# A change to a kernel

A Trainium2 kernel in raw Bass. Each change is traced through the code before it is run; then its result is given, and at the end why.

## The inputs

From the reference program:

~~~python
D_MODEL = 1024
BATCH = 1
SEQ = 1024
DEPTH = 1
CHUNK = 64
D_MIX = D_MODEL
M_HEADS = 4
M_WIDTH = D_MIX // 2
M_HEAD_DIM = M_WIDTH // M_HEADS
CONV_K = 4
A_HEADS = 4
A_WIDTH = D_MIX - M_WIDTH
A_VDIM = A_WIDTH // A_HEADS
A_QKDIM = A_VDIM // 2
D_IN = 4 * M_WIDTH + 2 * M_HEADS + 3 * A_WIDTH
N_BUCKETS = 32
MAX_DISTANCE = 128
Q_BLOCK = 128
N_EXPERTS = 32
TOP_K = 4
D_FF = D_MODEL
SWIGLU_LIMIT = 7.0
SWIGLU_ALPHA = 1.702
EXPERT_BLOCK = 128
EPS = 1e-5
kernel_name = "hybrid_mlstm_diffattn_moe_block"
_drawn_inputs = setup_inputs
def setup_inputs(seed: int = 0) -> dict:
    key = jax.random.key(seed)
    ks = jax.random.split(key, 24)
    f32 = jnp.float32
    nrm = lambda k, s, sc: jax.random.normal(k, s, f32) * sc
    gate_b = jnp.concatenate([
        nrm(ks[5], (DEPTH, M_HEADS), 0.1),
        3.0 + 3.0 * jax.random.uniform(ks[6], (DEPTH, M_HEADS), f32)], axis=-1)
    return {
        "x": jax.random.normal(ks[0], (BATCH, SEQ, D_MODEL), f32),
        "rel_bias": nrm(ks[1], (N_BUCKETS, A_HEADS), 0.5),
        "norm1_g": 1.0 + nrm(ks[2], (DEPTH, D_MODEL), 0.02),
        "w_in": nrm(ks[3], (DEPTH, D_MODEL, D_IN), D_MODEL ** -0.5),
        "conv_w": nrm(ks[4], (DEPTH, CONV_K, 2 * M_WIDTH), CONV_K ** -0.5),
        "conv_b": nrm(ks[7], (DEPTH, 2 * M_WIDTH), 0.01),
        "gate_b": gate_b,
        "mlstm_norm_g": 1.0 + nrm(ks[8], (DEPTH, M_WIDTH), 0.02),
        "lam_q1": nrm(ks[9], (DEPTH, A_QKDIM), 0.1),
        "lam_k1": nrm(ks[10], (DEPTH, A_QKDIM), 0.1),
        "lam_q2": nrm(ks[11], (DEPTH, A_QKDIM), 0.1),
        "lam_k2": nrm(ks[12], (DEPTH, A_QKDIM), 0.1),
        "diff_norm_g": 1.0 + nrm(ks[13], (DEPTH, A_VDIM), 0.02),
        "w_out": nrm(ks[14], (DEPTH, D_MIX, D_MODEL), D_MIX ** -0.5),
        "norm2_g": 1.0 + nrm(ks[15], (DEPTH, D_MODEL), 0.02),
        "router_w": nrm(ks[16], (DEPTH, D_MODEL, N_EXPERTS), D_MODEL ** -0.5),
        "router_b": nrm(ks[17], (DEPTH, N_EXPERTS), 0.01),
        "w_gu": nrm(ks[18], (DEPTH, N_EXPERTS, D_MODEL, 2 * D_FF), D_MODEL ** -0.5),
        "b_gu": nrm(ks[19], (DEPTH, N_EXPERTS, 2 * D_FF), 0.01),
        "w_down": nrm(ks[20], (DEPTH, N_EXPERTS, D_FF, D_MODEL), D_FF ** -0.5),
        "b_down": nrm(ks[21], (DEPTH, N_EXPERTS, D_MODEL), 0.01),
        "final_g": 1.0 + nrm(ks[22], (D_MODEL,), 0.02),
    }
def setup_inputs(seed=0):
    import zlib
    import numpy as np
    out = dict(_drawn_inputs(seed))
    spreads = {}
    factors = {'conv_b': 3.311, 'lam_k1': 4.294, 'b_gu': 8.0, 'b_down': 8.0, 'final_g': 2.824}
    for name, (base, spread) in spreads.items():
        noise = np.random.default_rng([zlib.crc32(name.encode()), seed]).standard_normal(out[name].shape)
        drawn = base * np.exp(spread * noise) if base else spread * noise
        out[name] = __import__('jax').numpy.asarray(drawn.astype(out[name].dtype))
    for name, factor in factors.items():
        out[name] = (out[name] * factor).astype(out[name].dtype)
    return out
~~~

## The kernel

This version passes the check below. Parts that the changes do not touch are left out, as marked.

~~~python
from contextlib import ExitStack
import numpy as np
import concourse.bass as bass
from concourse import mybir
F32 = mybir.dt.float32
F32R = mybir.dt.float32r
I32 = mybir.dt.int32
U32 = mybir.dt.uint32
ACT = mybir.ActivationFunctionType
ALU = mybir.AluOpType
X = mybir.AxisListType.X
P = 128
SEQ = 1024
D_MODEL = 1024
NT = SEQ // P
KT = D_MODEL // P
HEADS = 4
HD = 128
QKD = 64
CONV_K = 4
N_BUCKETS = 32
MAX_DISTANCE = 128
CHUNK = 64
N_REL = 3 * P - 1
# ... lines 25 to 28 left out
N_EXPERTS = 32
TOP_K = 4
D_FF = 1024
LIMIT = 7.0
ALPHA = 1.702
HEAD_CHAIN = 200
ds = bass.ds
class Steps:
    def __init__(self, sem, per=1, credit=0):
        self.sem, self.per, self.credit = sem, per, credit
    def at(self, turn, k):
        return turn * self.per + (self.credit + k)
class Chain:
    def __init__(self, per=0):
        self.per, self.base, self.n = per, 0, 0
    def turn(self, i):
        self.base, self.n = i * self.per, 0
    def next(self):
        self.n += 1
        return self.base + self.n
# ... lines 49 to 80 left out
    at, n = {}, 0
    for k, v in c.items():
        at[k] = (n, n + v.shape[1])
# ... lines 84 to 90 left out
def setup(nc, k):
# ... lines 92 to 115 left out
    with ExitStack() as c:
        table = c.enter_context(nc.sbuf_tensor("table", [N_BUCKETS, HEADS], F32))
        tabs = c.enter_context(nc.sbuf_tensor("tabs", [N_BUCKETS, HEADS, P], F32))
        rows = c.enter_context(nc.sbuf_tensor("rows", [P, HEADS, N_REL], F32))
# ... lines 120 to 154 left out
        def _(dve):
# ... lines 156 to 174 left out
            dve.tensor_copy(k.far[:, :], rows[:, :, 0]).then_inc(setup_chain, 1)
# ... lines 176 to 180 left out
            for h in range(HEADS):
                dve.tensor_tensor(k.near[:, h, P:], k.near[:, h, P:], k.c["chunk"], ALU.add).then_inc(setup_chain, 1)
                dve.wait_ge(setup_chain, step.next())
def norm_and_turn(nc, k):
    S = k.steps
    HALF = NT // 2
    x_loaded = [S(f"tile_loaded{t}", 16) for t in range(NT)]
# ... lines 188 to 195 stand in the diff
    low = S("u_low", NT)
    with ExitStack() as c:
        sb = lambda n, s, d=F32: c.enter_context(nc.sbuf_tensor(n, s, d))
        xt = sb("xt", [P, NT, D_MODEL])
# ... lines 200 to 212 left out
        def _(act):
            def root_means(g):
# ... lines 215 to 222 left out
                nc.scalar.activation(ms[:, at], ssq[:, at], ACT.Sqrt, scale=1.0 / D_MODEL,
                                     bias=k.eps[:, 0:1]).then_inc(mean_eps.sem, 1)
# ... lines 225 to 230 left out
        def _(dve):
            def scale(g):
# ... lines 233 to 266 left out
def token_projections(nc, k):
    S = k.steps
    GROUPS = 3
    HALF = HEADS * HD // 2
# ... lines 271 to 273 left out
    made = S("tok_made", 2 * NT, credit=1)
# ... lines 275 to 288 left out
    with ExitStack() as c:
        sb = lambda n, s, d=F32: c.enter_context(nc.sbuf_tensor(n, s, d))
        raw = [sb(f"wt_raw{p}", [P, KT, HALF]) for p in range(2)]
        wh = [sb(f"wt_h{p}", [P, KT, HALF], F32R) for p in range(2)]
        wl = [sb(f"wt_l{p}", [P, KT, HALF], F32R) for p in range(2)]
# ... lines 294 to 305 left out
        acc = [c.enter_context(nc.psum_tensor(f"acc{n}", [P, HEADS, HD], F32)) for n in range(4)]
# ... lines 307 to 465 left out
def heads(nc, k):
    S = k.steps
# ... lines 468 to 494 left out
    mean_eps = S("head_mean", 2)
    rstd_ready = S("head_rstd", 2)
# ... lines 497 to 504 left out
    ASCALE = float(QKD) ** -0.5
    with ExitStack() as c:
        sb = lambda n, s, d=F32: c.enter_context(nc.sbuf_tensor(n, s, d))
        raw = [sb(f"wc_raw{p}", [P, KT, P]) for p in range(2)]
        wh = [sb(f"wc_h{p}", [P, KT, P], F32R) for p in range(2)]
        wl = [sb(f"wc_l{p}", [P, KT, P], F32R) for p in range(2)]
# ... lines 511 to 536 left out
        big = [c.enter_context(nc.psum_tensor(f"big{p}", [P, SEQ], F32)) for p in range(2)]
# ... lines 538 to 625 left out
                    pe.transpose(k_ps, kT[:, at], k.c["ident"]).then_inc(sk.sem, 1)
# ... lines 627 to 734 left out
        def _(dve):
# ... lines 736 to 740 left out
            with dve.Fori(0, HEADS) as h:
# ... lines 742 to 747 left out
                def conv(j):
# ... lines 749 to 755 left out
                    for n in range(1, CONV_K):
                        ins = dve.scalar_tensor_tensor(out=cy[:, :], in0=src[:, n:n + SEQ], scalar=w(n),
# ... lines 758 to 771 left out
                for t in range(NT):
                    ins = dve.scalar_tensor_tensor(out=ee[:, t, :], in0=big[0][:, t * P:(t + 1) * P],
# ... lines 774 to 875 left out
class Kit:
    def __init__(self, nc, ctx, d, const_at):
        self.nc, self.ctx, self.d, self.const_at = nc, ctx, d, const_at
        self.passed = self.sem("waits_passed")
    def sb(self, name, shape, dt=F32):
        return self.ctx.enter_context(self.nc.sbuf_tensor(name, shape, dt))
    def sem(self, name):
        return self.ctx.enter_context(self.nc.semaphore(name))
    def steps(self, name, per=1, credit=0):
        return Steps(self.sem(name), per, credit)
def front(nc, k):
# ... lines 887 to 889 left out
    with ExitStack() as c:
        sb = lambda n, s, d=F32: c.enter_context(nc.sbuf_tensor(n, s, d))
# ... lines 892 to 899 left out
        norm_and_turn(nc, k)
        k.tok = sb("tok", [P, NT, 3, HEADS, VW])
# ... lines 902 to 915 stand in the diff
    w_loaded = [S(f"wo_loaded{n}", 16) for n in range(KT // 2)]
    small_loaded = S("route_tables_loaded", 16)
# ... lines 918 to 924 stand in the diff
    m_high = S("mix_high", 2, credit=2)
    m_low = S("mix_low", 2, credit=2)
    o_made = S("out_made", 2, credit=2)
    h_ready = S("h_ready", 2, credit=2)
    squares = S("h_squares", 2)
    root = S("h_root", 2)
    rstd_ready = S("h_rstd", 2, credit=2)
# ... lines 932 to 940 left out
    earlier = S("earlier", 2)
# ... lines 942 to 948 left out
    items = k.sem("items_chain")
# ... lines 950 to 952 left out
    with ExitStack() as c:
        sb = lambda n, s, d=F32: c.enter_context(nc.sbuf_tensor(n, s, d))
# ... lines 955 to 958 left out
        wh = sb("wo_h", [P, KT, D_MODEL], F32R)
        wl = sb("wo_l", [P, KT, D_MODEL], F32R)
# ... lines 961 to 963 left out
        blank = sb("blank", [P, 4 * P], I32)
        zrow = sb("zrow", [P, D_MODEL])
        two = range(2)
# ... lines 967 to 982 left out
        mask = sb("mask", [P, N_EXPERTS])
        macc = sb("macc", [P, N_EXPERTS])
        base = sb("base", [P, 1, N_EXPERTS])
        sf = sb("sf", [P, TOP_K])
# ... lines 987 to 993 stand in the diff
        t_ps = ps("t_ps", [P, KT, P])
        l_ps = ps("l_ps", [P, 512])
        r_ps = ps("r_ps", [P, 512])
        block = c.enter_context(nc.Block())
        E = N_EXPERTS
        def is_last(i):
            return isinstance(i, int) and i == LAST
        def first(i, p):
# ... lines 1002 to 1008 left out
        def _(sp):
# ... lines 1010 to 1014 left out
            def load_x(i, p):
                sp.dma_start(ht[p][:, :], x_tiles[ds(2 * i + p, 1)].rearrange("o p d -> (o p) d")).then_inc(x_loaded[p].sem, 16)
# ... lines 1017 to 1025 left out
            sp.dma_start(rb[:, :], k.d["router_b"].partition_broadcast(P)).then_inc(small_loaded.sem, 16)
            for q in range(2):
                for n in range(3):
# ... lines 1029 to 1036 stand in the diff
                for p in two:
                    if not is_last(i):
# ... lines 1039 to 1042 left out
                    sp.dma_start(k.h_dram[at, :], ht[p][:, :]).then_inc(stored[p].sem, 16)
                    sp.dma_start(k.u2_dram[at, :], ut[p][:, :]).then_inc(stored[p].sem, 16)
# ... lines 1045 to 1061 left out
        def _(act):
# ... lines 1063 to 1068 left out
            def mean_square(i, p):
# ... lines 1070 to 1076 left out
                nc.scalar.activation(sm[p][:, 1:2], sm[p][:, 0:1], ACT.Sqrt, scale=1.0 / D_MODEL,
                                     bias=k.eps[:, 0:1]).then_inc(root.sem, 1)
# ... lines 1079 to 1154 left out
        def _(dve):
# ... lines 1156 to 1189 left out
            def pair(i):
                step.turn(i)
                for p in two:
# ... lines 1193 to 1209 left out
                    for n in range(TOP_K):
                        ins = dve.tensor_scalar(oh[:, n, :], k.c["expert"], f8[:, n:n + 1], None, ALU.is_equal)
# ... lines 1212 to 1221 left out
                    for n in range(TOP_K):
                        dve.tensor_scalar(pair_of[p][:, n, 1:2].bitcast(F32), e4[:, n:n + 1], es[:, 1:2], None, ALU.mult)
                        ins = dve.tensor_copy(pair_of[p][:, n, 0:1], tokf[:, :])
# ... lines 1225 to 1229 left out
            for n in range(KT):
                dve.wait_ge(w_high.sem, w_high.at(n, 1))
                dve.tensor_tensor(wl[:, n, :], raw(n), wh[:, n, :], ALU.subtract).then_inc(w_low.sem, 1)
# ... lines 1233 to 1239 left out
            made = Chain()
            dve.memset(it[:, :], 1.0).then_inc(items, 1)
            dve.wait_ge(items, made.next())
# ... lines 1243 to 1253 stand in the diff
            dve.tensor_copy(iv[:, 3 * ITEMS:], it[:, 4:5]).then_inc(items, 1)
            dve.wait_ge(items, made.next())
            dve.wait_ge(item_mm, 2)
            dve.tensor_copy(it[:, 6:7], r_ps[0:E, 0:1]).then_inc(items, 1)
            dve.wait_ge(items, made.next())
            dve.tensor_tensor(it[:, 7:8], it[:, 6:7], it[:, 4:5], ALU.subtract).then_inc(items, 1)
            dve.wait_ge(items, made.next())
            index = k.c["index"][0:E, :]
            a, b, r = iw[:, 0:ITEMS], iw[:, ITEMS:2 * ITEMS], iw[:, 2 * ITEMS:]
            v = [iv[:, n * ITEMS:(n + 1) * ITEMS] for n in range(3)]
            dve.tensor_scalar(a, index, it[:, 7:8], None, ALU.is_ge).then_inc(items, 1)
            dve.wait_ge(items, made.next())
            dve.tensor_scalar(b, index, it[:, 6:7], None, ALU.is_lt).then_inc(items, 1)
# ... lines 1267 to 1273 stand in the diff
            dve.tensor_scalar(it[:, 5:6], k.c["self"][0:E, :], float(SEQ), None, ALU.mult).then_inc(items, 1)
            dve.wait_ge(items, made.next())
            dve.tensor_scalar(b, r, it[:, 5:6], None, ALU.add).then_inc(items, 1)
            dve.wait_ge(items, made.next())
            dve.tensor_tensor(v[1], b, a, ALU.mult).then_inc(items, 1)
# ... lines 1279 to 1287 stand in the diff
            dve.tensor_copy(k.items[:, :], l_ps[0:1, 0:3 * ITEMS + 1]).then_inc(items, 1)
            dve.wait_ge(items, made.next())
# ... lines 1290 to 1295 stand in the diff
                if n:
                    pool.wait_ge(b_parts.sem, b_parts.at(0, n))
                pool.tensor_copy(k.bias[hi, n * 1024:(n + 1) * 1024], b_raw[n][hi, :])
                pool.tensor_copy(b_hi[lo, :], b_raw[n][lo, :]).then_inc(b_high.sem, 1)
                pool.wait_ge(b_high.sem, b_high.at(0, n + 1))
# ... lines 1301 to 1307 stand in the diff
                    pool.sem_inc(k.passed, 1)
                    for n in range(TOP_K):
                        pool.indirect_dma_start(
                            out=k.slot_table, out_offset=bass.IndirectOffsetOnAxis(ap=si[p][:, n:n + 1].bitcast(U32), axis=0),
                            in_=pair_of[p][:, n, :], in_offset=None).then_inc(scattered[p].sem, 16)
                    pool.wait_ge(scattered[p].sem, scattered[p].at(i, 64))
                    pool.sem_inc(pairs_sent.sem, 1)
# ... lines 1315 to 1342 stand in the diff
        ps = lambda n, s: c.enter_context(nc.psum_tensor(n, s, F32))
        bias, raw = k.bias, k.raw
# ... lines 1345 to 1367 stand in the diff
            steps = l_split_pool if on_pool else l_split
            before = sum((c in POOL_CHUNKS) == on_pool for c in range(own + 1))
            return steps.sem, steps.at(i, turns * steps.per + before)
        @block.sync
        def _(sp):
            def chunk(i, e, ch):
                sp.wait_ge(*low_done(i, ch - RAW))
                sp.dma_start(raw[ch % RAW][:, :, :], k.d["w_experts"][ds(e, 1), ch % CH].rearrange("o p k n -> (o p) k n")
                             ).then_inc(raw_loaded[ch % RAW].sem, 16)
            items = count(sp)
            with sp.Fori(0, items) as i:
# ... lines 1379 to 1381 left out
                e = sp.value_load(k.items[0:1, ds(i + 1, 1)], min_val=0, max_val=N_EXPERTS - 1)
                for ch in range(CH, CH + RAW):
                    chunk(i, e, ch)
            for s in range(RAW):
# ... lines 1386 to 1404 stand in the diff
                               ALU.subtract).then_inc(l_split_pool.sem, 1)
# ... lines 1406 to 1443 stand in the diff
                with eng.If(both > 0):
                    body(i, 2)
                with eng.Else():
                    body(i, 1)
# ... lines 1448 to 1459 stand in the diff
                for b in range(blocks):
                    for n in range(2):
                        last = pe.transpose(a_ps[:, b, n, :], av[g % 2][:, b, n * P:(n + 1) * P], k.c["ident"])
                last.then_inc(act_turned.sem, 1)
            def products(i, ch, blocks):
                g, half = GROUP_OF[ch], HALF_OF[ch]
                if half == 0:
                    if g < 2:
                        pe.wait_ge(y_read.sem, y_read.at(i, g - 1))
# ... lines 1469 to 1485 stand in the diff
                pe.wait_ge(sel_ready.sem, sel_ready.at(i, 1))
                for ch in range(8):
                    products(i, ch, blocks)
                    if ch >= 3 and ch % 2 == 1:
# ... lines 1490 to 1493 left out
                products(i, 9, blocks)
                turn_act(i, 3, blocks)
                turn_x(i, 1)
                pe.wait_ge(a_low.sem, a_low.at(i, 4))
# ... lines 1498 to 1509 stand in the diff
            def high(i, ch):
                act.wait_ge(raw_loaded[ch % RAW].sem, raw_loaded[ch % RAW].at(i, 16 * (ch // RAW + 1)))
# ... lines 1512 to 1520 stand in the diff
                nc.scalar.activation(sg[:, 0:blocks, :], tg[:, 0:blocks, :], ACT.Sigmoid,
                                     scale=ALPHA).then_inc(sig_ready.sem, 1)
            def high_act(i, g, blocks):
# ... lines 1524 to 1544 stand in the diff
                        high_act(i, g, blocks)
                high_x(i, 0)
                high_act(i, 3, blocks)
                high_x(i, 1)
                high(i, CH)
                high(i, CH + 1)
# ... lines 1551 to 1597 stand in the diff
                    low(i, 2 * g + 4)
                    swiglu(i, g, blocks)
                    low(i, 2 * g + 5)
                    if g < 3:
                        low_act(i, g, blocks)
                low_x(i, 0)
                low_act(i, 3, blocks)
# ... lines 1605 to 1623 stand in the diff
        sb = lambda n, s, d=F32: c.enter_context(nc.sbuf_tensor(n, s, d))
        fg = sb("fg", [P, D_MODEL])
        ht = sb("h_all", [P, NT, D_MODEL])
        ot = sb("out_all", [P, NT, D_MODEL])
# ... lines 1628 to 1630 left out
        block = c.enter_context(nc.Block())
        @block.sync
        def _(sp):
            for t in range(NT):
# ... lines 1635 to 1641 stand in the diff
        def _(act):
            for g in range(2):
                for t in range(g * HALF, (g + 1) * HALF):
                    act.wait_ge(h_loaded[t].sem, h_loaded[t].at(1, 16))
                    nc.scalar.activation(ot[:, t, :], ht[:, t, :], ACT.Square, accum_out=ssq[:, t:t + 1]).then_inc(squares.sem, 1)
                act.wait_ge(squares.sem, squares.at(1, (g + 1) * HALF))
                at = slice(g * HALF, (g + 1) * HALF)
                nc.scalar.activation(rms[:, at], ssq[:, at], ACT.Sqrt, scale=1.0 / D_MODEL,
                                     bias=k.eps[:, 0:1]).then_inc(root.sem, 1)
        @block.vector
        def _(dve):
            dve.wait_ge(g_loaded.sem, g_loaded.at(0, 16))
            for g in range(2):
                at = slice(g * HALF, (g + 1) * HALF)
                dve.wait_ge(root.sem, root.at(1, g + 1))
                dve.reciprocal(rstd[:, at], rms[:, at]).then_inc(rstd_ready.sem, 1)
                dve.wait_ge(rstd_ready.sem, rstd_ready.at(1, g + 1))
                for t in range(g * HALF, (g + 1) * HALF):
# ... lines 1660 to 1672 stand in the diff
    final_norm(nc, k, out)
def lay_out(inputs):
# ... lines 1675 to 1688 left out
    half = lambda w: w.reshape(N_EXPERTS, 2, KT // 2, P, -1).transpose(1, 0, 3, 2, 4)
# ... lines 1690 to 1729 left out
~~~

## The check

Each version is built for the chip and then run in the instruction-level simulator with its race detector on. The run must end, and the outputs must be finite and agree with the reference within bounds. A version can fail by a data race, a semaphore race, a deadlock, NaN or inf, wrong values, a read of memory that it has not written, or a refusal by the build. The simulator fills memory that was never written with NaN and refuses most reads of bytes that still belong to an earlier tile. The race detector takes semaphore waits and drains, with what follows from them, as order. Queue order serves between TensorE's matmuls and transposes, except in the row-tile case below; on another engine it does not order a compute instruction's write after an earlier compute instruction's read, whatever the distance. It also counts as data races, when nothing orders them, two engines on one PSUM bank and 32-partition quadrant, reads included; two matmuls from different row tiles of one tiling mode into one bank and quadrant; and two Pool instructions in which different Q7 cores both read or both write the same 16 partitions, the cores being counted from each operand's start partition. A wait on an engine's compute instruction covers its earlier compute instructions. Most reads of SBUF or PSUM bytes last written under another tensor's name are refused, padding included.

## Change 1, to the kernel above

~~~diff
--- before.py
+++ after.py
@@ -188,8 +188,8 @@
     squares = S("squares", NT)
     mean_eps = S("mean_eps", 2)
     rstd_ready = S("rstd_ready", 2)
-    k.norm_steps = x_loaded, squares, mean_eps, rstd_ready
     scaled = S("x_scaled", NT)
+    k.norm_steps = x_loaded, squares, mean_eps, rstd_ready, scaled
     x_turned = S("x_turned", NT)
     weighted = S("u_weighted", NT)
     high = S("u_high", NT)
@@ -902,14 +902,16 @@
         token_projections(nc, k)
         heads(nc, k)
 ITEMS = 64
-ROUND = 2 * P
+HALF_ROWS = P // 2
+SPARE = 2 * P
+MOST = SEQ // P
 CH = 12
 RAW = 6
 PARTS = 4
 GROUP_OF = (0, 0, 1, 1, 2, 2, 3, 3, 4, 5, 4, 5)
 LAST_CHUNK = (1, 3, 5, 7, 10, 11)
 HALF_OF = (0, 1, 0, 1, 0, 1, 0, 1, 0, 0, 1, 1)
-POOL_CHUNKS = (11,)
+POOL_CHUNKS = (5, 11)
 def mix_and_route(nc, k):
     S = k.steps
     x_tiles = k.d["x"].rearrange("(t p) d -> t p d", p=P)
@@ -918,7 +920,7 @@
     w_high = S("wo_high", 1)
     w_low = S("wo_low", 1)
     blanks = S("blanks_made", 1)
-    blank_stored = S("blanks_stored", 16)
+    blank_stored = S("blanks_stored", 32)
     rows_stored = S("unused_rows_zeroed", 16)
     loaded = [S(f"mix_loaded{p}", 16) for p in range(2)]
     x_loaded = [S(f"residual_loaded{p}", 16) for p in range(2)]
@@ -987,7 +989,7 @@
         si = [sb(f"si{p}", [P, TOP_K], I32) for p in two]
         tokf = sb("tokf", [P, 1])
         pair_of = [sb(f"pair{p}", [P, TOP_K, 2], I32) for p in two]
-        it = sb("it", [N_EXPERTS, 8])
+        it = sb("it", [N_EXPERTS, 16])
         iv = sb("iv", [N_EXPERTS, 3 * ITEMS + 1])
         iw = sb("iw", [N_EXPERTS, 3 * ITEMS])
         o_ps = [ps(f"o_ps{p}", [P, D_MODEL]) for p in two]
@@ -1029,8 +1031,9 @@
                     sp.dma_start(b_raw[n][q * N_EXPERTS:(q + 1) * N_EXPERTS, :],
                                  k.d["b_experts"].rearrange("e g n -> e (g n)")[:, n * 1024:(n + 1) * 1024]).then_inc(b_loaded.sem, 16)
             sp.wait_ge(blanks.sem, blanks.at(0, 2))
-            sp.dma_start(k.slot_table.rearrange("(p n) o -> p (n o)", p=P), blank[:, :]).then_inc(blank_stored.sem, 16)
-            for n in range(ROUND // P):
+            sp.dma_start(k.slot_table[0:N_EXPERTS * SEQ].rearrange("(p n) o -> p (n o)", p=P), blank[:, :]).then_inc(blank_stored.sem, 16)
+            sp.dma_start(k.slot_table[N_EXPERTS * SEQ:].rearrange("(p n) o -> p (n o)", p=16), blank[0:16, 0:8]).then_inc(blank_stored.sem, 16)
+            for n in range(SPARE // P):
                 for rows in (k.h_dram, k.u2_dram):
                     sp.dma_start(rows[SEQ + n * P:SEQ + (n + 1) * P, :], zrow[:, :]).then_inc(rows_stored.sem, 16)
             def pair(i):
@@ -1243,11 +1246,11 @@
             dve.wait_ge(item_mm, 1)
             dve.tensor_copy(it[:, 0:1], l_ps[0:E, 0:1]).then_inc(items, 1)
             dve.wait_ge(items, made.next())
-            for n in range(1, 4):
-                ins = dve.tensor_scalar(it[:, n:n + 1], it[:, 0:1], float(ROUND * n), None, ALU.is_gt)
+            for n in range(1, MOST):
+                ins = dve.tensor_scalar(it[:, 7 + n:8 + n], it[:, 0:1], float(P * n + HALF_ROWS), None, ALU.is_gt)
             ins.then_inc(items, 1)
             dve.wait_ge(items, made.next())
-            dve.tensor_reduce(it[:, 5:6], it[:, 1:4], X, ALU.add).then_inc(items, 1)
+            dve.tensor_reduce(it[:, 5:6], it[:, 8:7 + MOST], X, ALU.add).then_inc(items, 1)
             dve.wait_ge(items, made.next())
             dve.tensor_scalar(it[:, 4:5], it[:, 5:6], 1.0, None, ALU.add).then_inc(items, 1)
             dve.wait_ge(items, made.next())
@@ -1267,7 +1270,7 @@
             dve.wait_ge(items, made.next())
             dve.tensor_tensor(a, a, b, ALU.mult).then_inc(items, 1)
             dve.wait_ge(items, made.next())
-            dve.tensor_scalar(r, index, it[:, 7:8], float(ROUND), ALU.subtract, ALU.mult).then_inc(items, 1)
+            dve.tensor_scalar(r, index, it[:, 7:8], float(P), ALU.subtract, ALU.mult).then_inc(items, 1)
             dve.wait_ge(items, made.next())
             dve.tensor_scalar(v[0], a, k.c["self"][0:E, :], None, ALU.mult).then_inc(items, 1)
             dve.wait_ge(items, made.next())
@@ -1279,9 +1282,11 @@
             dve.wait_ge(items, made.next())
             dve.tensor_scalar(b, r, -1.0, it[:, 0:1], ALU.mult, ALU.add).then_inc(items, 1)
             dve.wait_ge(items, made.next())
-            dve.tensor_scalar(b, b, float(P), None, ALU.is_gt).then_inc(items, 1)
-            dve.wait_ge(items, made.next())
-            dve.tensor_tensor(v[2], b, a, ALU.mult).then_inc(items, 1)
+            dve.scalar_tensor_tensor(out=a, in0=b, scalar=float(P + HALF_ROWS), in1=a,
+                                     op0=ALU.is_le, op1=ALU.mult).then_inc(items, 1)
+            dve.wait_ge(items, made.next())
+            dve.scalar_tensor_tensor(out=v[2], in0=b, scalar=float(P), in1=a,
+                                     op0=ALU.is_gt, op1=ALU.mult).then_inc(items, 1)
             dve.wait_ge(items, made.next())
             assert made.n == ITEM_STEPS
             dve.wait_ge(item_mm, 3)
@@ -1290,6 +1295,7 @@
         @block.gpsimd
         def _(pool):
             pool.sem_inc(pairs_sent.sem, pairs_sent.credit)
+            pool.memset(k.bias[2 * N_EXPERTS:, :].bitcast(F32), 0.0)
             pool.wait_ge(b_loaded.sem, b_loaded.at(0, 96))
             hi, lo = slice(0, N_EXPERTS), slice(N_EXPERTS, 2 * N_EXPERTS)
             for n in range(3):
@@ -1301,7 +1307,7 @@
                 pool.tensor_tensor(k.bias[lo, n * 1024:(n + 1) * 1024], b_raw[n][lo, :], b_hi[lo, :],
                                    ALU.subtract).then_inc(b_parts.sem, 1)
             pool.wait_ge(b_parts.sem, b_parts.at(0, 3))
-            pool.wait_ge(blank_stored.sem, blank_stored.at(0, 16))
+            pool.wait_ge(blank_stored.sem, blank_stored.at(0, 32))
             with pool.Fori(0, NT // 2) as i:
                 for p in two:
                     pool.wait_ge(slot_ready.sem, slot_ready.at(i, p + 1))
@@ -1315,28 +1321,31 @@
 ITEM_STEPS = 19
 def experts(nc, k):
     S = k.steps
+    H = HALF_ROWS
     raw_loaded = k.raw_loaded
     h_split = S("w_high_split", CH)
     l_split = S("w_low_split", CH - len(POOL_CHUNKS), credit=5)
     l_split_pool = S("w_low_split_pool", len(POOL_CHUNKS), credit=4)
     parts_used = S("parts_used", CH, credit=1)
-    idx_loaded = S("idx_loaded", 16)
+    idx_loaded = S("idx_loaded", 48)
     xg_loaded = S("xg_loaded", 32)
+    pairs_kept = S("next_pairs_kept", 1, credit=2)
     x_turned = S("xg_turned", 2)
     x_high = S("xg_high", 2)
     x_low = S("xg_low", 2)
     sel_ready = S("expert_picked", 1)
     gu_read = S("gate_up_read", 4)
+    folded = S("second_high_copied", 6)
     y_read = S("y_read", 2, credit=2)
     gate_ready = S("gate_clamped", 4)
     sig_ready = S("sigmoid_ready", 4)
-    prod = S("up_times_gate", 4)
+    prod = S("up_times_gate", 8)
     act_ready = S("act_ready", 4, credit=1)
     act_turned = S("act_turned", 4, credit=2)
     a_high = S("act_high", 4)
     a_low = S("act_low", 4, credit=1)
-    y_stored = S("y_stored", 32)
-    rows_added = S("rows_added", 1, credit=1)
+    y_stored = S("y_stored", 32, credit=32)
+    rows_added = S("rows_added", 1)
     mine_ready = S("mine_ready", 1)
     with ExitStack() as c:
         sb = lambda n, s, d=F32: c.enter_context(nc.sbuf_tensor(n, s, d))
@@ -1345,23 +1354,27 @@
         wh = [sb(f"wh{s}", [P, 4, 512], F32R) for s in range(PARTS)]
         wl = [sb(f"wl{s}", [P, 4, 512], F32R) for s in range(PARTS)]
         table = sb("pairs", [P, 2, 2], I32)
-        mine = [sb(f"mine{b}", [P, 2], I32) for b in range(2)]
+        ahead = sb("pairs_next", [P, 2, 2], I32)
+        mine = sb("pairs_mine", [P, 2, 2], I32)
         xg = [sb(f"xg{b}", [P, D_MODEL]) for b in range(2)]
-        xh = [sb(f"xh{b}", [P, KT, P], F32R) for b in range(2)]
-        xl = [sb(f"xl{b}", [P, KT, P], F32R) for b in range(2)]
-        sel = sb("sel", [2 * N_EXPERTS, P], F32R)
+        xh, xl = sb("xh", [P, KT, P], F32R), sb("xl", [P, KT, P], F32R)
+        ah, al = sb("ah", [P, KT, P], F32R), sb("al", [P, KT, P], F32R)
+        xb = sb("xb", [P, KT, P], F32R)
+        ab = sb("ab", [P, KT, P], F32R)
+        sel = sb("sel", [P, 2, P], F32R)
         tg = sb("tg", [P, 2, 256])
         sg = sb("sg", [P, 2, 256])
         uc = sb("uc", [P, 2, 256])
+        hh = sb("hh", [H, 512])
+        fold = sb("fold", [H, 512])
         av = [sb(f"av{s}", [P, 2, 256]) for s in range(2)]
-        ah = [sb(f"ah{b}", [P, KT, P], F32R) for b in range(2)]
-        al = [sb(f"al{b}", [P, KT, P], F32R) for b in range(2)]
         y = sb("y", [P, 2, D_MODEL])
         acc = [[ps(f"acc{s}{b}", [P, 512]) for b in range(2)] for s in range(2)]
         x_ps = ps("x_ps", [P, KT, P])
         a_ps = ps("a_ps", [P, 2, 2, P])
         block = c.enter_context(nc.Block())
         count = lambda eng: eng.value_load(k.items[0:1, 3 * ITEMS:3 * ITEMS + 1], min_val=1, max_val=ITEMS - 2)
+        gate = lambda rows, b: mine[rows, b, 1:2].bitcast(F32)
         def low_done(i, ch):
             turns, own = divmod(ch, CH)
             on_pool = own in POOL_CHUNKS
@@ -1386,19 +1399,19 @@
                 sp.wait_ge(raw_loaded[s].sem, raw_loaded[s].at(items, 16))
             sp.sem_inc(k.passed, 1)
         def fetch(pool, n):
-            slot = pool.value_load(k.items[0:1, ds(n + ITEMS, 1)], min_val=0, max_val=N_EXPERTS * SEQ - ROUND)
-            pool.dma_start(table[:, :, :], k.slot_table[ds(slot, ROUND), :].rearrange("(b p) o -> p b o", p=P)
-                           ).then_inc(idx_loaded.sem, 16)
-            pool.wait_ge(idx_loaded.sem, idx_loaded.at(n, 16))
-            pool.sem_inc(k.passed, 1)
-            for b in range(2):
+            slot = pool.value_load(k.items[0:1, ds(n + ITEMS, 1)], min_val=0, max_val=N_EXPERTS * SEQ - P)
+            pool.dma_start(table[:, 0, :], k.slot_table[ds(slot, P), :]).then_inc(idx_loaded.sem, 16)
+            for q in range(2):
+                pool.dma_start(table[q * H:(q + 1) * H, 1, :], k.slot_table[ds(slot + P, H), :]).then_inc(idx_loaded.sem, 16)
+        def gather(pool):
+            for b, rows in ((0, slice(0, P)), (1, slice(0, H))):
                 pool.indirect_dma_start(
-                    out=xg[b][:, :], out_offset=None, in_=k.u2_dram,
-                    in_offset=bass.IndirectOffsetOnAxis(ap=table[:, b, 0:1].bitcast(U32), axis=0)).then_inc(xg_loaded.sem, 16)
+                    out=xg[b][rows, :], out_offset=None, in_=k.u2_dram,
+                    in_offset=bass.IndirectOffsetOnAxis(ap=table[rows, b, 0:1].bitcast(U32), axis=0)).then_inc(xg_loaded.sem, 16)
         def pick(pool, n):
             e = pool.value_load(k.items[0:1, ds(n, 1)], min_val=0, max_val=N_EXPERTS - 1)
-            pool.tensor_copy(sel[:, :], k.c["pick"][0:2 * N_EXPERTS, ds(e, 1)].broadcast_to([2 * N_EXPERTS, P])
-                             ).then_inc(sel_ready.sem, 1)
+            pool.tensor_copy(sel[:, 0, :], k.c["pick"][:, ds(e, 1)].broadcast_to([P, P]))
+            pool.tensor_copy(sel[:, 1, 0:H], k.c["pick"][:, ds(e, 1)].broadcast_to([P, H])).then_inc(sel_ready.sem, 1)
         def pool_low(pool, i, ch):
             pool.wait_ge(h_split.sem, h_split.at(i, ch + 1))
             pool.tensor_tensor(wl[ch % PARTS][:, :, :], raw[ch % RAW][:, :, :], wh[ch % PARTS][:, :, :],
@@ -1406,38 +1419,55 @@
         @block.gpsimd
         def _(pool):
             pool.sem_inc(l_split_pool.sem, l_split_pool.credit)
-            pool.sem_inc(rows_added.sem, rows_added.credit)
+            pool.sem_inc(y_stored.sem, y_stored.credit)
             fetch(pool, 0)
+            pool.memset(xg[1][H:, :], 0.0).then_inc(pairs_kept.sem, 1)
+            pool.memset(sel[:, 1, H:].bitcast(F32), 0.0).then_inc(pairs_kept.sem, 1)
+            pool.wait_ge(idx_loaded.sem, idx_loaded.at(0, 48))
+            pool.sem_inc(k.passed, 1)
+            gather(pool)
             pick(pool, 0)
+            pool.wait_ge(xg_loaded.sem, xg_loaded.at(0, 32))
+            pool.tensor_copy(ahead[:, :, :], table[:, :, :]).then_inc(pairs_kept.sem, 1)
+            pool.wait_ge(pairs_kept.sem, pairs_kept.at(0, 1))
+            pool.sem_inc(k.passed, 1)
+            fetch(pool, 1)
             with pool.Fori(0, count(pool)) as i:
-                for b in range(2):
-                    last = pool.tensor_copy(mine[b][:, :], table[:, b, :])
-                last.then_inc(mine_ready.sem, 1)
+                pool.wait_ge(x_turned.sem, x_turned.at(i, 2))
+                pool.wait_ge(idx_loaded.sem, idx_loaded.at(i, 96))
+                pool.sem_inc(k.passed, 1)
+                gather(pool)
+                pool_low(pool, i, 5)
+                pool.wait_ge(y_stored.sem, y_stored.at(i, 0))
+                pool.sem_inc(rows_added.sem, 1)
+                pool.wait_ge(pairs_kept.sem, pairs_kept.at(i, 1))
+                pool.tensor_copy(mine[:, :, :], ahead[:, :, :]).then_inc(mine_ready.sem, 1)
                 pool.wait_ge(mine_ready.sem, mine_ready.at(i, 1))
-                pool.wait_ge(x_turned.sem, x_turned.at(i, 2))
-                pool.wait_ge(xg_loaded.sem, xg_loaded.at(i, 32))
+                pool.wait_ge(xg_loaded.sem, xg_loaded.at(i, 64))
+                pool.tensor_copy(ahead[:, :, :], table[:, :, :]).then_inc(pairs_kept.sem, 1)
+                pool.wait_ge(pairs_kept.sem, pairs_kept.at(i, 2))
                 pool.sem_inc(k.passed, 1)
-                fetch(pool, i + 1)
-                for ch in POOL_CHUNKS:
-                    pool_low(pool, i, ch)
+                fetch(pool, i + 2)
+                pool_low(pool, i, 11)
                 pool.wait_ge(parts_used.sem, parts_used.at(i, 10))
                 pick(pool, i + 1)
                 both = pool.value_load(k.items[0:1, ds(i + 2 * ITEMS, 1)], min_val=0, max_val=1)
                 pool.wait_ge(y_read.sem, y_read.at(i, 2))
                 pool.sem_inc(k.passed, 1)
-                def add(b, n):
+                def add(b, rows, n):
                     pool.indirect_dma_start(
-                        out=k.h_dram, out_offset=bass.IndirectOffsetOnAxis(ap=mine[b][:, 0:1].bitcast(U32), axis=0),
-                        in_=y[:, b, :], in_offset=None, compute_op=ALU.add).then_inc(y_stored.sem, n)
+                        out=k.h_dram, out_offset=bass.IndirectOffsetOnAxis(ap=mine[rows, b, 0:1].bitcast(U32), axis=0),
+                        in_=y[rows, b, :], in_offset=None, compute_op=ALU.add).then_inc(y_stored.sem, n)
                 with pool.If(both > 0):
-                    add(0, 16)
-                    add(1, 16)
+                    add(0, slice(0, P), 16)
+                    add(1, slice(0, H), 16)
                 with pool.Else():
-                    add(0, 32)
-                pool.wait_ge(y_stored.sem, y_stored.at(i, 32))
-                pool.sem_inc(rows_added.sem, 1)
+                    add(0, slice(0, P), 32)
             items = count(pool)
             pool.wait_ge(xg_loaded.sem, xg_loaded.at(items, 32))
+            pool.wait_ge(idx_loaded.sem, idx_loaded.at(items, 96))
+            pool.wait_ge(y_stored.sem, y_stored.at(items, 0))
+            pool.sem_inc(k.passed, 1)
         def per_item(eng, body):
             with eng.Fori(0, count(eng)) as i:
                 both = eng.value_load(k.items[0:1, ds(i + 2 * ITEMS, 1)], min_val=0, max_val=1)
@@ -1448,12 +1478,14 @@
         @block.tensor
         def _(pe):
             pe.sem_inc(parts_used.sem, parts_used.credit)
+            def turn(b):
+                for n in range(KT):
+                    last = pe.transpose(x_ps[:, n, :], xg[b][:, n * P:(n + 1) * P], k.c["ident"])
+                last.then_inc(x_turned.sem, 1)
             def turn_x(i, b):
                 pe.wait_ge(xg_loaded.sem, xg_loaded.at(i, 64))
                 pe.wait_ge(x_low.sem, x_low.at(i, 2 + b))
-                for n in range(KT):
-                    last = pe.transpose(x_ps[:, n, :], xg[b][:, n * P:(n + 1) * P], k.c["ident"])
-                last.then_inc(x_turned.sem, 1)
+                turn(b)
             def turn_act(i, g, blocks):
                 pe.wait_ge(act_ready.sem, act_ready.at(i, g + 1))
                 pe.wait_ge(a_low.sem, a_low.at(i, g))
@@ -1469,17 +1501,20 @@
                     else:
                         pe.wait_ge(gu_read.sem, gu_read.at(i, g - 1))
                     for b in range(blocks):
-                        pe.matmul(acc[g % 2][b][:, :], sel[:, :], bias[:, g * 512:(g + 1) * 512], start=True, stop=False)
+                        pe.matmul(acc[g % 2][b][:, :], sel[:, b, :], bias[:, g * 512:(g + 1) * 512], start=True, stop=False)
                 pe.wait_ge(*low_done(i, ch))
                 s = ch % PARTS
-                hi, lo = (xh, xl) if g < 4 else (ah, al)
+                hi, lo, both = (xh, xl, xb) if g < 4 else (ah, al, ab)
                 for kk in range(4):
                     n = half * 4 + kk
-                    for b in range(blocks):
-                        out, end = acc[g % 2][b][:, :], half == 1 and kk == 3
-                        pe.matmul(out, lo[b][:, n, :], wh[s][:, kk, :], start=False, stop=False)
-                        pe.matmul(out, hi[b][:, n, :], wl[s][:, kk, :], start=False, stop=False)
-                        last = pe.matmul(out, hi[b][:, n, :], wh[s][:, kk, :], start=False, stop=end)
+                    end = half == 1 and kk == 3
+                    out = acc[g % 2][0][:, :]
+                    pe.matmul(out, lo[:, n, :], wh[s][:, kk, :], start=False, stop=False)
+                    pe.matmul(out, hi[:, n, :], wl[s][:, kk, :], start=False, stop=False)
+                    last = pe.matmul(out, hi[:, n, :], wh[s][:, kk, :], start=False, stop=end)
+                    if blocks == 2:
+                        pe.matmul(acc[g % 2][1][0:H, :], both[:, n, H:], wl[s][:, kk, :], start=False, stop=False)
+                        last = pe.matmul(acc[g % 2][1][:, :], both[:, n, :], wh[s][:, kk, :], start=False, stop=end)
                 last.then_inc(parts_used.sem, 1)
             def item(i, blocks):
                 pe.wait_ge(x_low.sem, x_low.at(i, 2))
@@ -1498,12 +1533,11 @@
                 products(i, 10, blocks)
                 products(i, 11, blocks)
             pe.sem_inc(act_turned.sem, act_turned.credit)
+            pe.wait_ge(pairs_kept.sem, pairs_kept.at(0, 0))
             for b in range(2):
                 pe.wait_ge(xg_loaded.sem, xg_loaded.at(0, 32))
                 pe.wait_ge(x_low.sem, x_low.at(0, b))
-                for n in range(KT):
-                    last = pe.transpose(x_ps[:, n, :], xg[b][:, n * P:(n + 1) * P], k.c["ident"])
-                last.then_inc(x_turned.sem, 1)
+                turn(b)
             per_item(pe, item)
         @block.scalar
         def _(act):
@@ -1512,9 +1546,20 @@
                 if ch >= PARTS - 1:
                     act.wait_ge(parts_used.sem, parts_used.at(i, ch - PARTS + 1))
                 nc.scalar.activation(wh[ch % PARTS][:, :, :], raw[ch % RAW][:, :, :], ACT.Copy).then_inc(h_split.sem, 1)
+            def copy_x(b):
+                if b == 0:
+                    return nc.scalar.activation(xh[:, :, :], x_ps[:, :, :], ACT.Copy)
+                return nc.scalar.activation(xb[:, :, H:], x_ps[:, :, 0:H], ACT.Copy)
             def high_x(i, b):
                 act.wait_ge(x_turned.sem, x_turned.at(i, 2 + b + 1))
-                nc.scalar.activation(xh[b][:, :, :], x_ps[:, :, :], ACT.Copy).then_inc(x_high.sem, 1)
+                copy_x(b).then_inc(x_high.sem, 1)
+            def fold_high(i, g):
+                act.wait_ge(parts_used.sem, parts_used.at(i, LAST_CHUNK[g] + 1))
+                if g == 0:
+                    act.wait_ge(y_read.sem, y_read.at(i, 0))
+                else:
+                    act.wait_ge(gu_read.sem, gu_read.at(i, g))
+                nc.scalar.activation(hh[:, :], acc[g % 2][1][H:, :], ACT.Copy).then_inc(folded.sem, 1)
             def sigmoid(i, g, blocks):
                 act.wait_ge(gate_ready.sem, gate_ready.at(i, g + 1))
                 act.wait_ge(act_ready.sem, act_ready.at(i, g))
@@ -1524,21 +1569,31 @@
                 act.wait_ge(act_turned.sem, act_turned.at(i, g + 1))
                 if g == 0:
                     act.wait_ge(parts_used.sem, parts_used.at(i, 0))
-                for b in range(blocks):
-                    last = nc.scalar.activation(ah[b][:, 2 * g:2 * g + 2, :], a_ps[:, b, :, :], ACT.Copy)
+                last = nc.scalar.activation(ah[:, 2 * g:2 * g + 2, :], a_ps[:, 0, :, :], ACT.Copy)
+                if blocks == 2:
+                    last = nc.scalar.activation(ab[:, 2 * g:2 * g + 2, H:], a_ps[:, 1, :, 0:H], ACT.Copy)
                 last.then_inc(a_high.sem, 1)
             def out(i, half, blocks):
                 act.wait_ge(parts_used.sem, parts_used.at(i, LAST_CHUNK[4 + half] + 1))
-                act.wait_ge(rows_added.sem, rows_added.at(i, 0))
+                act.wait_ge(rows_added.sem, rows_added.at(i, 1))
                 act.wait_ge(mine_ready.sem, mine_ready.at(i, 1))
-                for b in range(blocks):
-                    last = nc.scalar.activation(y[:, b, half * 512:half * 512 + 512], acc[half][b][:, :], ACT.Copy,
-                                                scale=mine[b][:, 1:2].bitcast(F32))
-                last.then_inc(y_read.sem, 1)
+                first = nc.scalar.activation(y[:, 0, half * 512:half * 512 + 512], acc[half][0][:, :], ACT.Copy,
+                                             scale=gate(slice(0, P), 0))
+                if blocks == 1:
+                    first.then_inc(y_read.sem, 1)
+                else:
+                    if half == 0:
+                        act.wait_ge(gu_read.sem, gu_read.at(i, 4))
+                    else:
+                        act.wait_ge(y_read.sem, y_read.at(i, 1))
+                    nc.scalar.activation(hh[:, :], acc[half][1][H:, :], ACT.Copy,
+                                         scale=gate(slice(H, P), 1)).then_inc(folded.sem, 1)
             def item(i, blocks):
                 high(i, 3)
                 for g in range(4):
                     high(i, 2 * g + 4)
+                    if blocks == 2:
+                        fold_high(i, g)
                     sigmoid(i, g, blocks)
                     high(i, 2 * g + 5)
                     if g < 3:
@@ -1551,47 +1606,73 @@
                 out(i, 0, blocks)
                 high(i, CH + 2)
                 out(i, 1, blocks)
+                if blocks == 1:
+                    act.wait_ge(y_read.sem, y_read.at(i, 2))
+                    act.sem_inc(folded.sem, folded.per)
+            nc.scalar.preload_act_table(ACT.Sigmoid)
             act.sem_inc(y_read.sem, y_read.credit)
             for ch in range(PARTS - 1):
                 high(0, ch)
             for b in range(2):
                 act.wait_ge(x_turned.sem, x_turned.at(0, b + 1))
-                nc.scalar.activation(xh[b][:, :, :], x_ps[:, :, :], ACT.Copy).then_inc(x_high.sem, 1)
+                copy_x(b).then_inc(x_high.sem, 1)
             per_item(act, item)
         @block.vector
         def _(dve):
             dve.sem_inc(act_ready.sem, act_ready.credit)
             dve.sem_inc(a_low.sem, a_low.credit)
+            dve.memset(tg[H:, 1, :], 0.0)
+            dve.memset(uc[H:, 1, :], 0.0)
             def low(i, ch):
                 if ch % CH in POOL_CHUNKS:
                     return
                 dve.wait_ge(h_split.sem, h_split.at(i, ch + 1))
                 dve.tensor_tensor(wl[ch % PARTS][:, :, :], raw[ch % RAW][:, :, :], wh[ch % PARTS][:, :, :],
                                   ALU.subtract).then_inc(l_split.sem, 1)
+            def rest_x(b):
+                if b == 0:
+                    return dve.tensor_tensor(xl[:, :, :], x_ps[:, :, :], xh[:, :, :], ALU.subtract)
+                return dve.tensor_tensor(xb[:, :, 0:H], x_ps[:, :, 0:H], xb[:, :, H:], ALU.subtract)
             def low_x(i, b):
                 dve.wait_ge(x_high.sem, x_high.at(i, 2 + b + 1))
-                dve.tensor_tensor(xl[b][:, :, :], x_ps[:, :, :], xh[b][:, :, :], ALU.subtract).then_inc(x_low.sem, 1)
+                rest_x(b).then_inc(x_low.sem, 1)
             def swiglu(i, g, blocks):
                 dve.wait_ge(parts_used.sem, parts_used.at(i, LAST_CHUNK[g] + 1))
-                for b in range(blocks):
-                    last = dve.tensor_scalar(tg[:, b, :], acc[g % 2][b][:, 0:256], LIMIT, None, ALU.min)
-                last.then_inc(gate_ready.sem, 1)
-                for b in range(blocks):
-                    last = dve.tensor_scalar(uc[:, b, :], acc[g % 2][b][:, 256:512], LIMIT, -LIMIT, ALU.min, ALU.max)
-                last.then_inc(gu_read.sem, 1)
-                dve.wait_ge(gu_read.sem, gu_read.at(i, g + 1))
+                first, second = acc[g % 2]
+                gate_1 = dve.tensor_scalar(tg[:, 0, :], first[:, 0:256], LIMIT, None, ALU.min)
+                if blocks == 1:
+                    gate_1.then_inc(gate_ready.sem, 1)
+                up_1 = dve.tensor_scalar(uc[:, 0, :], first[:, 256:512], LIMIT, -LIMIT, ALU.min, ALU.max)
+                if blocks == 1:
+                    up_1.then_inc(gu_read.sem, 1)
+                    dve.wait_ge(gu_read.sem, gu_read.at(i, g + 1))
+                    dve.sem_inc(prod.sem, 1)
+                else:
+                    dve.wait_ge(folded.sem, folded.at(i, g + 1))
+                    dve.tensor_tensor(fold[:, :], second[0:H, :], hh[:, :], ALU.add).then_inc(gu_read.sem, 1)
+                    dve.wait_ge(gu_read.sem, gu_read.at(i, g + 1))
+                    dve.tensor_scalar(tg[0:H, 1, :], fold[:, 0:256], LIMIT, None, ALU.min).then_inc(gate_ready.sem, 1)
+                    dve.tensor_scalar(uc[0:H, 1, :], fold[:, 256:512], LIMIT, -LIMIT, ALU.min, ALU.max).then_inc(prod.sem, 1)
+                    dve.wait_ge(prod.sem, prod.at(i, 2 * g + 1))
+                    dve.wait_ge(gate_ready.sem, gate_ready.at(i, g + 1))
                 a, b_, s = uc[:, 0:blocks, :], tg[:, 0:blocks, :], sg[:, 0:blocks, :]
                 dve.scalar_tensor_tensor(out=a, in0=a, scalar=1.0, in1=b_, op0=ALU.add, op1=ALU.mult).then_inc(prod.sem, 1)
-                dve.wait_ge(prod.sem, prod.at(i, g + 1))
+                dve.wait_ge(prod.sem, prod.at(i, 2 * g + 2))
                 dve.wait_ge(sig_ready.sem, sig_ready.at(i, g + 1))
                 dve.wait_ge(act_turned.sem, act_turned.at(i, g - 1))
                 dve.tensor_tensor(av[g % 2][:, 0:blocks, :], a, s, ALU.mult).then_inc(act_ready.sem, 1)
             def low_act(i, g, blocks):
                 dve.wait_ge(a_high.sem, a_high.at(i, g + 1))
-                for b in range(blocks):
-                    last = dve.tensor_tensor(al[b][:, 2 * g:2 * g + 2, :], a_ps[:, b, :, :],
-                                             ah[b][:, 2 * g:2 * g + 2, :], ALU.subtract)
+                at = slice(2 * g, 2 * g + 2)
+                last = dve.tensor_tensor(al[:, at, :], a_ps[:, 0, :, :], ah[:, at, :], ALU.subtract)
+                if blocks == 2:
+                    last = dve.tensor_tensor(ab[:, at, 0:H], a_ps[:, 1, :, 0:H], ab[:, at, H:], ALU.subtract)
                 last.then_inc(a_low.sem, 1)
+            def out_second(i, half):
+                dve.wait_ge(folded.sem, folded.at(i, 5 + half))
+                dve.scalar_tensor_tensor(out=y[0:H, 1, half * 512:half * 512 + 512], in0=acc[half][1][0:H, :],
+                                         scalar=gate(slice(0, H), 1), in1=hh[:, :],
+                                         op0=ALU.mult, op1=ALU.add).then_inc(y_read.sem, 1)
             def item(i, blocks):
                 low(i, 3)
                 for g in range(4):
@@ -1605,19 +1686,22 @@
                 low_x(i, 1)
                 low(i, CH)
                 low(i, CH + 1)
+                if blocks == 2:
+                    out_second(i, 0)
                 low(i, CH + 2)
+                if blocks == 2:
+                    out_second(i, 1)
             dve.sem_inc(l_split.sem, l_split.credit)
             for ch in range(PARTS - 1):
                 low(0, ch)
             for b in range(2):
                 dve.wait_ge(x_high.sem, x_high.at(0, b + 1))
-                dve.tensor_tensor(xl[b][:, :, :], x_ps[:, :, :], xh[b][:, :, :], ALU.subtract).then_inc(x_low.sem, 1)
+                rest_x(b).then_inc(x_low.sem, 1)
             per_item(dve, item)
 def final_norm(nc, k, out):
     S = k.steps
     HALF = NT // 2
-    h_loaded, squares, root, rstd_ready = k.norm_steps
-    normed = S("normed", NT)
+    h_loaded, squares, root, rstd_ready, normed = k.norm_steps
     stored = S("out_stored", 16)
     g_loaded = S("fg_loaded", 16)
     with ExitStack() as c:
@@ -1635,7 +1719,7 @@
                 sp.dma_start(ht[:, t, :], k.h_dram[t * P:(t + 1) * P, :]).then_inc(h_loaded[t].sem, 16)
             sp.dma_start(fg[:, :], k.d["final_g"].partition_broadcast(P)).then_inc(g_loaded.sem, 16)
             for t in range(NT):
-                sp.wait_ge(normed.sem, normed.at(0, t + 1))
+                sp.wait_ge(normed.sem, normed.at(1, t + 1))
                 sp.dma_start(out[t * P:(t + 1) * P, :], ot[:, t, :]).then_inc(stored.sem, 16)
             sp.wait_ge(stored.sem, stored.at(0, 16 * NT))
         @block.scalar
@@ -1660,13 +1744,13 @@
                     dve.scalar_tensor_tensor(out=ot[:, t, :], in0=ht[:, t, :], scalar=rstd[:, t:t + 1], in1=fg[:, :],
                                              op0=ALU.mult, op1=ALU.mult).then_inc(normed.sem, 1)
 def back(nc, k, out):
-    k.h_dram = nc.dram_tensor("h_dram", (SEQ + ROUND, D_MODEL), F32, kind="Internal").ap()
-    k.u2_dram = nc.dram_tensor("u2_dram", (SEQ + ROUND, D_MODEL), F32, kind="Internal").ap()
-    k.slot_table = nc.dram_tensor("slot_table", (N_EXPERTS * SEQ, 2), I32, kind="Internal").ap()
+    k.h_dram = nc.dram_tensor("h_dram", (SEQ + SPARE, D_MODEL), F32, kind="Internal").ap()
+    k.u2_dram = nc.dram_tensor("u2_dram", (SEQ + SPARE, D_MODEL), F32, kind="Internal").ap()
+    k.slot_table = nc.dram_tensor("slot_table", (N_EXPERTS * SEQ + HALF_ROWS, 2), I32, kind="Internal").ap()
     k.items = k.sb("items", [1, 3 * ITEMS + 1], I32)
     with ExitStack() as c:
         k.raw = [c.enter_context(nc.sbuf_tensor(f"raw{s}", [P, 4, 512], F32)) for s in range(RAW)]
-        k.bias = c.enter_context(nc.sbuf_tensor("bias", [2 * N_EXPERTS, 6 * 512], F32R))
+        k.bias = c.enter_context(nc.sbuf_tensor("bias", [P, 6 * 512], F32R))
         k.raw_loaded = [k.steps(f"raw_loaded{s}", 16 * CH // RAW) for s in range(RAW)]
         mix_and_route(nc, k)
         experts(nc, k)
~~~

### Trace

1. Hunks in order.
- `scaled` joins `k.norm_steps`; `final_norm` reuses it as `normed` at turn 1.
- New constants `HALF_ROWS`, `SPARE`, `MOST`; `POOL_CHUNKS = (5, 11)`.
- `blank_stored` per 32, with a second DMA for 64 extra `slot_table` rows; `it` widens to 16 columns.
- Item thresholds become 128n+64, stride `P`; the `both` flag comes from two `scalar_tensor_tensor`.
- Pool memset of `k.bias[64:]`; `bias` now has 128 partitions.
- Semaphores: new `pairs_kept`, `folded`; changed `idx_loaded`, `prod`, `y_stored`, `rows_added`.
- Buffers: `ahead`, `mine`, `xb`, `ab`, `hh`, `fold`, `sel` [P,2,P].
- Pool: `fetch` and `gather` split, two memsets, prefetch two items ahead.
- PE: the second block is packed as lo|hi halves in `acc[..][1]`.
- ACT: `fold_high`, new `out`, `preload_act_table`.
- DVE: memsets of `tg`, `uc`, the fold, `out_second`.
- DRAM sizes.

2. Does the assert hold? One `made.next()` is removed and one added, so `made.n` stays 19 = `ITEM_STEPS`. `scaled` reaches 8 in the first norm, and `normed.at(1, t+1)` = 9..16 matches eight further increments.

3. Item arithmetic. An expert with c rows gets 1 + #{n in 1..7: c > 128n+64} items.
- c=150: one item, remainder 150 in (128,192], `both`=1, 192 rows covered.
- c=200: two items, remainders 200 (`both`=0) and 72.
- c=1024: 960 < 1024 gives eight items.
The flags land in `it[:, 8:15]`, the range that the reduce reads. `ds(slot + P, H)` ends at most at 32768+64, the new table size. The tail blank is 64×2 = 16×8 words, and Pool waits for 32. The last `fetch(pool, i + 2)` has index at most 63 < `ITEMS`. All indices stay in bounds.

4. Values of the packed block. `sel[:,1,0:H]` holds the pick and `sel[:,1,H:]` zero, so rows 0..63 of `acc[..][1]` start with the bias and rows 64..127 with zero. `both[:, n, H:]` (hi) times `wl` adds to rows 0..63; `both[:, n, :]` times `wh` adds lo·wh to rows 0..63 and hi·wh to rows 64..127. The fold sums the three terms. The start matmul covers all four quadrants, so later matmuls accumulate. `table[64:,1]` repeats the same 64 pairs, so `gate(slice(H, P), 1)` is the matching gate. `bias[64:]` is zero; the rows 64..127 of `k.c["pick"]` are built in lines left out. The algebra is right.

5. The bias memset on Pool: `pool.memset(k.bias[2 * N_EXPERTS:, :]...)` starts at partition 64, so by the check's counting cores 0..3 write partitions 64..127. Its neighbours write `k.bias[hi]` (0..31), `b_hi[lo]` and `k.bias[lo]` (32..63), none in 64..127. `pool.wait_ge(b_parts.sem, b_parts.at(0, 3))` then covers the memset as an earlier instruction. No conflict arises here.

6. The Pool prologue of `experts`:
`pool.memset(xg[1][H:, :], 0.0).then_inc(pairs_kept.sem, 1)`
`pool.memset(sel[:, 1, H:].bitcast(F32), 0.0).then_inc(pairs_kept.sem, 1)`
The first output starts at partition 64: core 0 writes 64..79, core 1 80..95, core 2 96..111, core 3 112..127. The second starts at partition 0: core 4 writes 64..79, up to core 7 on 112..127. Does anything stand between them? The lines are adjacent, with no wait and no drain. The Trainium skill, "GPSIMD Engine Reference", states that consecutive Pool instructions are no barrier between the Q7 cores: a core begins the next instruction once its own share is done. The check counts two Pool instructions in which different cores both write the same 16 partitions, and its wording names partitions, not bytes. The next wait, on `idx_loaded` at 48, is met by DMAs and says nothing about the memsets; Pool first waits on `pairs_kept` at 3, after `pick(pool, 0)`, whose copies into `sel[:, ...]` collide with the `xg[1]` memset in the same way. This is an unordered pair on every schedule: a data race.

7. Pool counts, trips 0, 1 and last.
- `idx_loaded`: 48 after fetch 0, 96 after fetch 1; trip i waits 48i+96, and the next fetch is issued after that wait. The final wait 48·items+96 matches.
- `pairs_kept`: 2 from the memsets, 3 after the first `ahead` copy; trip i waits 3+i, then 4+i.
- `table` is rewritten only after `xg_loaded` at 32i+64 and the `ahead` copy.
- `mine` is rewritten after `y_stored` at 32i+32, which follows `y_read.at(i-1, 2)`, so the ACT and DVE gate reads are finished.
- `xg` is regathered after `x_turned.at(i, 2)`; PE reads `xg[1][64:]` after `pairs_kept` ≥ 2.
These counts agree.

8. `y_stored` is raised to 32 by `pool.sem_inc` before its first DMA. The Trainium skill, "DMA: Bandwidth & Descriptors", asks that a DMA semaphore be dedicated and zero at first use. This is a possible fault, met at the end of item 0, later than step 6.

9. Split counts. `l_split` has per 10, `l_split_pool` per 2. `low_done(i, 5)` = 4+2i+1 and `low_done(i, 11)` = 4+2i+2, in the order Pool issues them. Is there a cycle? Chunk 5 needs `h_split` at 12i+6, which needs `parts_used` of chunks 0 and 1; those need `sel_ready` and `x_low` from the previous trip. `rows_added` at i+1 comes right after chunk 5, before ACT's `out`. No wait closes a loop.

10. `hh`, `fold` and PSUM.
- ACT writes `hh` after `gu_read.at(i, g)`, the DVE fold that read it; for g=0 after `y_read.at(i, 0)`; in `out` after `gu_read` 4 or `y_read` 1.
- DVE reads `second[0:H]` after `folded`, so ACT is done with that bank.
- PE restarts `acc` after `gu_read` or `y_read`; with two blocks both are downstream of `folded`, which covers ACT's read of `acc[half][0]`.
- With one block ACT adds 6 to `folded` and DVE adds the missing `prod` step, giving 6 and 8 per item on both paths.
- `fold` is rewritten after the earlier waits on `prod` and `gate_ready`.
- `tg[64:,1]` and `uc[64:,1]` are zeroed by DVE and covered by `gate_ready`; (0+1)·0 keeps them zero.
Each access has its wait.

11. Build. The fold and `out_second` take one PSUM input each, with SBUF operands at partition 0. SBUF shrinks: 8 KiB fewer split tiles against about 4.5 KiB added. Semaphores grow by one net; the total cannot be formed from the printed lines. On F32 memsets into float32r operands, on a float32r matmul with 64 output rows and on `preload_act_table`, the Trainium skill does not say.

12. Weighing. A build refusal from step 11 would come first but rests on no printed line. The pair of memsets in step 6 is unordered on every schedule and is met at the start of `experts`, before the possible fault of step 8. The forecast is a data race between Q7 cores on partitions 64..127.

Verdict before the run: it fails with a data race (chance of passing: 17 in 100).

### Result

The version failed with a data race.

~~~text
RaceCondition: Serialization hazard (Pool instruction with Q7 core 0 writing SBUF partitions 64-79 then Pool instruction with Q7 core 4 writing SBUF partitions 64-79): the earlier instruction is Pool instruction #58 and engine Pool is only synchronized with Pool instructions through #54 when the current instruction issues; two Q7 cores both reading, or both writing, the same 16 SBUF partitions at the same time can corrupt data and hang the Pool engine (seen on trn2 hardware). Make the Pool engine wait for the earlier instruction's completion before it issues the current one.
Earlier instruction:
I-5191 :  PL Memset out=[dt.float32@xg1_set+65536:[[1024, 64], [1, 1024]]] mode=Const constant=0  update:S[next_pairs_kept]++1
Current instruction:
I-5192 :  PL Memset out=[dt.float32@sel_set+192:[[256, 128], [1, 64]]] mode=Const constant=0  update:S[next_pairs_kept]++1
~~~

## Trying a fix

Step 6 found it: instruction #58, the `xg[1][H:, :]` memset, has core 0 on partitions 64-79, where core 4 of the following `sel` memset also writes; Pool is synchronized only through #54. A wait at `pairs_kept` count 1 between them also covers `pick` and the `ahead` copy.

~~~diff
--- before.py
+++ after.py
@@ -1423,4 +1423,5 @@
             fetch(pool, 0)
             pool.memset(xg[1][H:, :], 0.0).then_inc(pairs_kept.sem, 1)
+            pool.wait_ge(pairs_kept.sem, pairs_kept.at(0, -1))
             pool.memset(sel[:, 1, H:].bitcast(F32), 0.0).then_inc(pairs_kept.sem, 1)
             pool.wait_ge(idx_loaded.sem, idx_loaded.at(0, 48))
~~~

`pairs_kept.at(0, -1)` is 0 + 2 - 1 = 1, which only the first memset can supply, so the second starts after it. No count changes and no cycle arises, since that memset waits for nothing. The later Pool compute outputs in `experts` start at partition 0 and keep one core mapping. What remains is a fault hidden behind this one: the nonzero start of `y_stored`, the left-out rows of `pick`, or the packed float32r matmul. Passing is likelier than not. Chance of passing: 77 in 100.

The patched version stopped with an error in the simulator.

~~~text
RuntimeError: Attempt to update semaphore #251 y_stored in software dma but it must start at 0 and instead its value is 32
~~~

### A second try, on top of the first

The first fault is gone: the two memsets no longer collide, and another fault that it hid now shows, the one step 8 held possible. The message finds `y_stored` at 32 when a software DMA first updates it. `pool.sem_inc(y_stored.sem, y_stored.credit)` put 32 there, and the adds of item 0 are its first DMAs. The change moved the wait to `y_stored.at(i, 0)` and gave a DMA semaphore a count by instruction. The trip waits 32 + 32i, so 32 must still arrive before trip 0. Dropping the credit would make trip 0 wait for a register value of 0, which the credits on `act_ready` and `a_low` avoid; returning to a wait at the trip's end would undo the overlap. Two Pool DMAs of 16 into `y`, which has no reader yet, supply the same 32 from 0.

~~~diff
--- before.py
+++ after.py
@@ -1420,5 +1420,6 @@
         def _(pool):
             pool.sem_inc(l_split_pool.sem, l_split_pool.credit)
-            pool.sem_inc(y_stored.sem, y_stored.credit)
+            for b in range(2):
+                pool.dma_start(y[:, b, :], k.u2_dram[0:P, :]).then_inc(y_stored.sem, 16)
             fetch(pool, 0)
             pool.memset(xg[1][H:, :], 0.0).then_inc(pairs_kept.sem, 1)
~~~

`y_stored` starts at 0 and reaches 32 by DMA; trip i still waits 32i + 32 and the end 32·items + 32. ACT writes `y` only after `rows_added`, raised behind that wait, and DVE only after ACT's `folded`, so the filling is ordered before them. The source rows were stored in the earlier block, as for `gather`. The risk is a further fault first met after item 0, in the unrun adds, the `ahead` hand-over or `final_norm`. Chance of passing: 73 in 100.

The patched version passed the check.

The patched version ends with values in bounds and no race reported, though it was not run on a chip. Both patches cure: the memsets are ordered, and `y_stored` starts at 0. Given up: Pool waits out the `xg[1]` memset, and two filler DMAs move rows that nobody uses. The overlap of the adds with the next trip stays. That a register wait for 0 must be avoided was not tested. The waits that finish the stores into `u2_dram` before the fillers read it stand in lines left out; `gather` depends on them as well.

## Why change 1 failed

The rule of the first fault comes from the check and its message: different Q7 cores, counted from the operand's start partition, may not both write the same 16 partitions unordered, even in different tensors. The message reports that on trn2 such a pair can corrupt data and hang the Pool engine.

Before the change Pool's prologue in `experts` held two credits, `fetch` and `pick`, with no memset beside them.

The second fault has another rule: a semaphore that a software DMA updates has to be 0 when the first such update comes. The simulator enforces it, and step 8 cites the page that states it. Before the change the credit stood on `rows_added`, which instructions alone raise, and `y_stored` had none. The filler DMAs keep the head start of 32 but deliver it as DMA completions.

The trace in hindsight. Step 6 decided the first run: it named both memsets, the two cores and the partitions. Step 8 named the second fault and rightly placed it later; the second run turned its possible fault into a certain one.

The first run reached `experts`, so the build doubts of step 11 (F32 memsets into float32r tiles, the 64-row matmul, `preload_act_table`, the semaphore total) were closed for the builder. Step 5's bias memset raised nothing. The collision with `pick(pool, 0)` in step 6 follows from the same rule, but no run named it: the first run stopped earlier, and the added wait orders it too.

Step 4 rested on left-out lines for `k.c["pick"]`, and step 9 on partly omitted item loops. The patched version's pass supports both for the checked inputs.

To carry over. When a change adds or moves a Pool compute instruction, number the Q7 cores from each operand's start partition. Compare the instruction with the earlier Pool instructions whose completion Pool has not yet waited for, and with the later ones up to the next wait on its own completion. Where both instructions write, or both read, the same partitions under different cores, they must be ordered by such a wait or a drain, or one of them must move to another engine or start partition, even when the tensors differ. When a change gives a semaphore a starting credit, check whether a software DMA updates it: its first update has to find 0.
